# A change to a kernel

A Trainium2 kernel in raw Bass. Each change is traced through the code before it is run; then its result is given, and at the end why.

## The inputs

From the reference program:

~~~python
D_MODEL = 1024
BATCH = 1
SEQ = 128
DEPTH = 2
DEC_BATCH = 1
DEC_SEQ = 128
PAST_LEN = 128
GRID_W = 64
MIX_WIDTH = D_MODEL
DA_HEADS = 4
DA_QK = 64
DA_V = 2 * DA_QK
DA_WIDTH = DA_HEADS * DA_V
NA_HEADS = 4
NA_DIM = 64
NA_WIDTH = NA_HEADS * NA_DIM
NA_ROWS = 8
NA_COLS = 16
NA_QBLOCK = 16
NA_KBAND = 2 * NA_COLS
POOL_WINDOWS = (2, 4, 8, 16)
POOL_CH = 64
POOL_WIDTH = len(POOL_WINDOWS) * POOL_CH
IN_COLS = 3 * DA_WIDTH + 3 * NA_WIDTH + POOL_WIDTH
ROPE_THETA = 10000.0
Q_BLOCK = 128
N_EXPERTS = 64
TOP_K = 8
N_GROUPS = 8
TOPK_GROUPS = 4
EXPERT_DIM = 256
SHARED_DIM = 256
ROUTED_SCALE = 2.5
EPS = 1e-6
NEG = -1e30
kernel_name = 'hybrid_diffattn_natten_pool_moe_prefix_step'
_drawn_inputs = setup_inputs
def setup_inputs(seed: int = 0) -> dict:
    key = jax.random.key(seed)
    ks = iter(jax.random.split(key, 40))
    D = D_MODEL
    def nrm(shape, s):
        return jax.random.normal(next(ks), shape, jnp.float32) * s
    return {
        'x_prompt': nrm((BATCH, SEQ, D), 1.0),
        'x_sample': nrm((DEC_BATCH, DEC_SEQ, D), 1.0),
        'cache_diff_k': nrm((DEC_BATCH, DEPTH, PAST_LEN, DA_HEADS, 2 * DA_QK), 1.0),
        'cache_diff_v': nrm((DEC_BATCH, DEPTH, PAST_LEN, DA_HEADS, DA_V), 1.0),
        'cache_na_k': nrm((DEC_BATCH, DEPTH, PAST_LEN, NA_HEADS, NA_DIM), 1.0),
        'cache_na_v': nrm((DEC_BATCH, DEPTH, PAST_LEN, NA_HEADS, NA_DIM), 1.0),
        'c': nrm((DEC_BATCH, D), 1.0),
        'c_ctx': nrm((D,), 1.0),
        'w_ada': nrm((DEPTH, D, 6 * D), 0.5 * D ** -0.5),
        'b_ada': nrm((DEPTH, 6 * D), 0.02),
        'g_pre_mix': 1.0 + nrm((DEPTH, D), 0.02),
        'g_post_mix': 1.0 + nrm((DEPTH, D), 0.02),
        'g_pre_ffn': 1.0 + nrm((DEPTH, D), 0.02),
        'g_post_ffn': 1.0 + nrm((DEPTH, D), 0.02),
        'w_in': nrm((DEPTH, D, IN_COLS), D ** -0.5),
        'w_out': nrm((DEPTH, MIX_WIDTH, D), MIX_WIDTH ** -0.5),
        'diff_lambda': nrm((DEPTH, 4, DA_QK), 0.1),
        'g_diff': 1.0 + nrm((DEPTH, DA_V), 0.02),
        'na_bias': nrm((DEPTH, NA_HEADS, 2 * NA_ROWS - 1, 2 * NA_COLS - 1), 0.1),
        'pool_w': nrm((DEPTH, len(POOL_WINDOWS), POOL_CH, POOL_CH), POOL_CH ** -0.5),
        'pool_scale': 1.0 + nrm((DEPTH, POOL_WIDTH), 0.02),
        'w_router': nrm((DEPTH, D, N_EXPERTS), D ** -0.5),
        'b_router': nrm((DEPTH, N_EXPERTS), 0.01),
        'w_gate': nrm((DEPTH, N_EXPERTS, D, EXPERT_DIM), D ** -0.5),
        'w_up': nrm((DEPTH, N_EXPERTS, D, EXPERT_DIM), D ** -0.5),
        'w_down': nrm((DEPTH, N_EXPERTS, EXPERT_DIM, D), EXPERT_DIM ** -0.5),
        'ws_gate': nrm((DEPTH, D, SHARED_DIM), D ** -0.5),
        'ws_up': nrm((DEPTH, D, SHARED_DIM), D ** -0.5),
        'ws_down': nrm((DEPTH, SHARED_DIM, D), SHARED_DIM ** -0.5),
    }
def setup_inputs(seed=0):
    import zlib
    import numpy as np
    out = dict(_drawn_inputs(seed))
    spreads = {}
    factors = {'g_post_ffn': 3.71, 'na_bias': 5.89, 'pool_scale': 3.372}
    for name, (base, spread) in spreads.items():
        noise = np.random.default_rng([zlib.crc32(name.encode()), seed]).standard_normal(out[name].shape)
        drawn = base * np.exp(spread * noise) if base else spread * noise
        out[name] = __import__('jax').numpy.asarray(drawn.astype(out[name].dtype))
    for name, factor in factors.items():
        out[name] = (out[name] * factor).astype(out[name].dtype)
    return out
~~~

## The kernel

This version passes the check below. Parts that the changes do not touch are left out, as marked.

~~~python
import math
from contextlib import ExitStack
import numpy as np
import concourse.bass as bass
from concourse import mybir
D = 1024
DEPTH = 2
T = 128
NG = 2
PAST = 128
P = 128
KT = D // P
DA_H, DA_QK, DA_V = 4, 64, 128
DA_W = DA_H * DA_V
NA_H, NA_DIM = 4, 64
NA_W = NA_H * NA_DIM
NA_ROWS, NA_COLS, GRID_W = 8, 16, 64
WINDOWS = (2, 4, 8, 16)
POOL_CH = 64
IN_COLS = 3 * DA_W + 3 * NA_W + len(WINDOWS) * POOL_CH
NA_AT = 3 * DA_W
POOL_AT = NA_AT + 3 * NA_W
N_EXP, F = 64, 256
FT = F // P
N_EXP_GROUPS, TOP_GROUPS = 8, 4
ROUTED_SCALE = 2.5
EPS = 1e-6
NEG = -1e30
HALF = 512
SLOTS = 64
PAIRS = N_EXP // 2
ROUNDS = NG * T // SLOTS
VISITS = PAIRS * ROUNDS
NULL = VISITS
BIG = 3e38
ADA = 6
ITEM = 12288
GU, DN = 4096, 8192
BLOCK, RING = 4096, 6
QUARTER = D // 4
BCAST = NG * 4
EARLY = 2
ADA_IN_ATTENTION = (((2, 1), (2, 1)), ((1, 0), (1, 0)))
ADA_AFTER_OUT = (1, 1)
def ada_order(layer):
    out = [("ada", layer, i, a) for i in range(3 if layer else EARLY, ADA) for a in range(2)]
    if layer + 1 < DEPTH:
        out += [("ada", layer + 1, i, a) for i in range(3) for a in range(2)]
    return out
def blocks_before_experts(layer):
    first = [("ada", 0, i, a) for i in range(EARLY) for a in range(2)] if layer == 0 else []
    ada = ada_order(layer)
    n = len(ada) - 2 * ADA_AFTER_OUT[layer]
    assert n == 2 * sum(sum(g) for g in ADA_IN_ATTENTION[layer])
    def split(name, parts):
        return [b for k in range(parts) for b in ((name, k), ("hi", name, k))]
    return first + [("spare", 0), ("spare", 1)] + split("in", 5) + ada[:n] + split("out", 2) + ada[n:] + [("shared_gu",), ("shared_dn",)]
STATIC = [blocks_before_experts(l) for l in range(DEPTH)]
FIRST_BLOCK = [sum(len(b) for b in STATIC[:l]) for l in range(DEPTH)]
SPLIT = [(l, b[1:]) for l, blocks in enumerate(STATIC) for b in blocks if b[0] == "hi"]
VECTORS = [b for blocks in STATIC for b in blocks if b[0] == "ada"]
PAIR_AT = [(FIRST_BLOCK[l] + len(STATIC[l])) % RING for l in range(DEPTH)]
assert all(p % 3 == 0 for p in PAIR_AT)
def const_layout():
    at, where = 0, {}
    for name, n in (("ident", P), ("cos", 64), ("sin", 32), ("band", 4 * P), ("before", 64),
                    ("slot", SLOTS), ("row", 1), ("visit", VISITS), ("earlier", P), ("minus_half", 4)):
        where[name] = (at, n)
        at += n
    return where, at
def program(nc, io):
    f32, f32r, bf16, i32 = mybir.dt.float32, mybir.dt.float32r, mybir.dt.bfloat16, mybir.dt.int32
    ALU, ACT, AX = mybir.AluOpType, mybir.ActivationFunctionType, mybir.AxisListType
# ... lines 74 to 76 left out
    def sb(name, shape, dt=f32, at=None):
        size = int(np.prod(shape[1:])) * (2 if dt == bf16 else 4)
        size = (size + 31) // 32 * 32
        start = cursor[0] if at is None else at
        if at is None:
            cursor[0] += size
        assert start + size <= 229344, (name, start + size)
        return nc.alloc_sbuf_tensor_at(name, shape, dt, offset=start)
    W = sb("weights", [P, 2 * ITEM])
# ... lines 86 to 106 left out
    earlier = sb("earlier", [P, P], bf16)
    ones = sb("ones", [P, P], bf16)
    ident16 = sb("ident16", [P, P], bf16)
# ... lines 110 to 112 left out
    U = sb("U", [P, NG, IN_COLS])
# ... lines 114 to 131 left out
    def comb_of(g):
        K = T * (1 + g)
        return U[:, g, 0:DA_H * K].rearrange("p (h k) -> p h k", h=DA_H)
    cursor[0] = shared_region
    x3 = sb("x_parts", [P, NG, 3, KT, P], bf16)
    xgT_at = cursor[0]
    xgT = sb("gathered", [P, 2, KT, P])
    pick = sb("pick", [P, 2, NG, 2 * SLOTS + 8], bf16)
# ... lines 140 to 147 left out
    RK = sb("slot_of", [P, NG, 2 * (VISITS + 1)])
# ... lines 149 to 180 left out
    C = {k: const[:, a:a + n] for k, (a, n) in where.items()}
    ident = C["ident"]
    ctx = ExitStack()
    with ctx:
        PS = ctx.enter_context(nc.psum_tensor("PS", [P, 8, HALF], f32))
        def sem(name):
            return ctx.enter_context(nc.semaphore(name))
# ... lines 188 to 214 left out
        LOOP = ("picked", "ga_mm", "xg_a", "xg_d", "gu_mm", "silu_done", "hid_done", "ht_mm", "hidT_done",
                "put_mm", "slots_done", "down_mm", "yhi_done", "ylo_done", "sc_mm",
                "gu_in0", "gu_in1", "dn_in0", "dn_in1")
        L = [{n: sem(f"{n}_{l}") for n in LOOP} for l in range(DEPTH)]
        block = ctx.enter_context(nc.Block())
        def rows(w):
            return w.rearrange("(p j) n -> p (j n)", p=P)
        def pair_at(l, buf):
            return (PAIR_AT[l] + 3 * buf) % RING * BLOCK
        def use_block(engine, layer, what):
            k = next(FIRST_BLOCK[l] + b.index(what) for l, b in enumerate(STATIC) if what in b and layer in (None, l))
            at = ring_of(k)
            engine.wait_ge(block_in[at], 16 * loads_of(k))
            return W[:, at * BLOCK:(at + 1) * BLOCK]
        def ring_of(k):
            return k % RING
        def loads_of(k):
            every = [b for layer in STATIC for b in layer]
            return sum({"shared_gu": 2, "hi": 0, "spare": 0}.get(every[m][0], 1) for m in range(k % RING, k + 1, RING))
        def block_done(engine, k):
# ... lines 235 to 249 left out
            else:
                engine.wait_ge(shd_mm, l + 1)
        def split_block(l, name, part):
            m = SPLIT.index((l, (name, part)))
            k = FIRST_BLOCK[l] + STATIC[l].index((name, part))
            at, hi = ring_of(k) * BLOCK, ring_of(k + 1) * BLOCK
            return m, k, W[:, at:at + BLOCK], Wr[:, at:at + BLOCK], Wr[:, hi:hi + BLOCK]
        def load_pair(sp, l, buf, expert, names=("w_gate", "w_up", "w_down")):
            at = pair_at(l, buf)
            gu = W[:, at:at + 2 * GU].rearrange("p (e g n) -> p e g n", e=2, g=2)
            dn = W[:, at + DN:at + ITEM].rearrange("p (e n) -> p e n", e=2)
            for name in names:
                dst, done = {"w_gate": (gu[:, :, 0, :], "gu_in"), "w_up": (gu[:, :, 1, :], "gu_in"), "w_down": (dn, "dn_in")}[name]
                src = io[name][l, bass.ds(expert, 2), :, :].rearrange("e (p j) n -> p e (j n)", p=P)
                sp.dma_start(dst, src).then_inc(L[l][f"{done}{buf}"], 16)
        @block.sync
        def _(sp):
            sp.dma_start(c_in[:, 0, :], io["c_ctx"].rearrange("(p j) -> p j", p=P)).then_inc(c_loaded, 16)
            sp.dma_start(c_in[:, 1, :], io["c"][0, :].rearrange("(p j) -> p j", p=P)).then_inc(c_loaded, 16)
            for l in range(DEPTH):
                for m, what in enumerate(STATIC[l]):
                    k = FIRST_BLOCK[l] + m
                    at = ring_of(k)
                    if l and m in (0, 5):
                        sp.wait_ge(*((L[l - 1]["gu_mm"], count) if m == 0 else (L[l - 1]["down_mm"], count * 2)))
                        sp.sem_inc(sp_passed, 1)
                    if what[0] in ("hi", "spare"):
# ... lines 277 to 280 left out
                    def cols(name, layer, a, n):
                        return io[name][layer].rearrange("(p j) n -> p j n", p=P)[:, :, a:a + n]
# ... lines 283 to 309 left out
                with sp.Fori(2, count, 2) as i:
                    for b in range(2):
                        visit = sp.value_load(visits[0:1, bass.ds(i + b, 1)], min_val=0, max_val=NULL)
                        expert = sp.snap((visit & (PAIRS - 1)) * 2)
                        sp.wait_ge(L[l]["gu_mm"], i + (b - 1))
                        sp.sem_inc(sp_passed, 1)
                        load_pair(sp, l, b, expert, ("w_gate", "w_up"))
# ... lines 317 to 325 left out
        def _(pool):
            broadcasts, steps = [0], [0]
            def idle():
                if broadcasts[0]:
                    pool.wait_ge(bcast, broadcasts[0])
                if steps[0]:
                    pool.wait_ge(pool_step, steps[0])
            def step(ins):
                ins.then_inc(pool_step, 1)
                steps[0] += 1
            def broadcast(part, k):
                idle()
                for g in range(NG):
                    for q in range(4):
                        nc.gpsimd.partition_broadcast(mb[:, k, g, q * QUARTER:(q + 1) * QUARTER],
                                                      modv[32 * q:32 * q + 1, 3 * part + k, g, :]).then_inc(bcast, 1)
                        broadcasts[0] += 1
            def root(q):
                idle()
                for g in range(NG):
                    pool.wait_ge(squares, NG * q + g + 1)
                    step(nc.gpsimd.tensor_scalar(rstd[:, g:g + 1], ss[:, g:g + 1], EPS, None, ALU.add))
                    pool.wait_ge(pool_step, steps[0])
                    nc.gpsimd.tensor_tensor(rstd[:, g:g + 1], rstd[:, g:g + 1], C["minus_half"][:, 0:1], ALU.pow).then_inc(rstd_ready, 1)
                pool.wait_ge(rstd_ready, NG * (q + 1))
            def root_of_heads(n):
                idle()
                pool.wait_ge(oa_ms, n)
                nc.gpsimd.tensor_tensor(rstd[:, 4:8], rstd[:, 4:8], C["minus_half"], ALU.pow).then_inc(oa_rstd, 1)
                pool.wait_ge(oa_rstd, n)
# ... lines 356 to 362 left out
            for l in range(DEPTH):
                def small(dst, src):
                    pool.dma_start(dst, src).then_inc(small_in, 16)
# ... lines 366 to 375 left out
                small(lam4[:, :, :], io["diff_lambda"][l].partition_broadcast(P))
                pool.dma_start(wr[:, :, :], rows(io["w_router"][l]).rearrange("p (j e) -> p j e", j=KT)).then_inc(router_in, 16)
                pool.dma_start(brt[:, :], io["b_router"][l].partition_broadcast(P)).then_inc(router_in, 16)
                pool.wait_ge(u_d, 5 * l + 2)
# ... lines 380 to 427 left out
        def _(pe):
            mm = nc.tensor.matmul
            def transpose_rows(g, banks):
                for j in range(KT):
                    src = h[:, g, :].rearrange("t (p j) -> t j p", j=KT)[:, j, :]
                    last = nc.tensor.transpose(PS[:, banks + j // 4, (j % 4) * P:(j % 4 + 1) * P], src, ident)
                last.then_inc(tr_mm, 1)
            def hT_wait(r, g):
                pe.wait_ge(hT_a, NG * r + g + 1)
                pe.wait_ge(hT_d, NG * r + g + 1)
            def attention(l, g):
                n = NG * l + g + 1
                K = T * (1 + g)
# ... lines 441 to 470 left out
                def other_scores():
                    for hh in range(NA_H // 2):
                        for par in range(2):
                            r0 = 64 * par
                            col = hh * K
                            last = mm(PS[:, 5 + par, col:col + T], qkT[r0:r0 + 64, 8 + hh, :], qkT[r0:r0 + 64, 10 + hh, :], start=True, stop=True)
                            if g:
                                last = mm(PS[:, 5 + par, col + T:col + K], qkT[r0:r0 + 64, 8 + hh, :], cacheT[r0:r0 + 64, 4 + hh, :], start=True, stop=True)
                    last.then_inc(ns_mm, 1)
# ... lines 480 to 520 left out
                last.then_inc(npv_mm, 1)
            def split_product(l, name, part, r, banks, done):
                m, k, _, lo, hi = split_block(l, name, part)
                pe.wait_ge(w_high, m + 1)
# ... lines 525 to 541 left out
            last_in = {}
            def modulate(halves, bank):
                if bank in last_in:
                    pe.wait_ge(mod_ready, last_in[bank])
                started[0] += 1
                last_in[bank] = started[0]
# ... lines 548 to 556 left out
            def modulation(l, n, banks):
                for k in range(n):
                    modulate([pending[l].pop(0) for _ in range(2)], banks[k])
# ... lines 560 to 562 left out
            for l in range(DEPTH):
                S = L[l]
# ... lines 565 to 599 left out
                for g in range(NG):
                    for j in range(KT):
                        last = mm(PS[:, 7, g * N_EXP:(g + 1) * N_EXP], hT[:, j, g, :], wr[:, j, :], start=j == 0, stop=j == KT - 1)
                last.then_inc(rlog_mm, 1)
                wsg = use_block(pe, l, ("shared_gu",)).rearrange("p (g j n) -> p g j n", g=2, j=KT)
                for g in range(NG):
                    for j in range(KT):
                        last = mm(PS[:, 4 + g, :].rearrange("p (a n) -> p a n", a=2), hT[:, j, g, :], wsg[:, :, j, :],
                                  start=j == 0, stop=j == KT - 1)
                    last.then_inc(sh_mm, 1)
                    if g == 0:
                        pe.wait_ge(mask_ready, l + 1)
                        mm(PS[:, 7, 128:192], earlier[:, :], maskb[:, 0, :], start=True, stop=True)
                        mm(PS[:, 7, 192:256], earlier[:, :], maskb[:, 1, :], start=True, stop=False)
                        mm(PS[:, 7, 192:256], ones[:, :], maskb[:, 0, :], start=False, stop=True)
                        mm(PS[:, 7, 256:320], ones[:, :], maskb[:, 0, :], start=True, stop=False)
                        mm(PS[:, 7, 256:320], ones[:, :], maskb[:, 1, :], start=False, stop=True).then_inc(rank_mm, 1)
                pe.wait_ge(sh_hid, NG * (l + 1))
                for g in range(NG):
                    for j in range(FT):
                        src = shid[:, g, :].rearrange("t (p j) -> t j p", j=FT)[:, j, :]
                        last = nc.tensor.transpose(PS[:, 6, (2 * g + j) * P:(2 * g + j + 1) * P], src, ident)
                last.then_inc(sht_mm, 1)
                pe.wait_ge(item_ready, l + 1)
                mm(PS[0:1, 7, 320:448], item[:, 0:1], ident, start=True, stop=True).then_inc(item_mm, 1)
                pe.wait_ge(shT_ready, l + 1)
                wsd = use_block(pe, l, ("shared_dn",))
                for g in range(NG):
                    for n in range(2):
                        for j in range(FT):
                            last = mm(PS[:, 2 * g + n, :], shT[:, g, j, :],
                                      wsd[:, j * D + n * HALF:j * D + (n + 1) * HALF],
                                      start=j == 0, stop=j == FT - 1, skip_group_check=True)
                last.then_inc(shd_mm, 1)
                def gather(u, half):
                    for j in range(4):
                        jj = 4 * half + j
                        for g in range(NG):
                            for part in range(3):
                                last = mm(PS[:, 5, j * P:(j + 1) * P], x3[:, g, part, jj, :], pick[:, u % 2, g, 0:P],
                                          start=(g, part) == (0, 0), stop=(g, part) == (1, 2), skip_group_check=True)
                    last.then_inc(S["ga_mm"], 1)
                def scatter_prep(u):
                    for g in range(NG):
                        nc.tensor.transpose(PS[:, 6, 64 * g:64 * (g + 1)].bitcast(bf16), pick[:, u % 2, g, 0:P], ident16[:, :])
                    for g in range(NG):
                        last = mm(PS[:, 6, 128:134], pick[:, u % 2, g, 0:P], pick[:, u % 2, g, P:P + 6],
                                  start=g == 0, stop=g == NG - 1, skip_group_check=True)
                    last.then_inc(S["put_mm"], 1)
                def scatter(u):
                    for g in range(NG):
                        for part, y in enumerate((yhi, ylo)):
                            for n in range(2):
                                last = mm(PS[:, 2 * g + n, :], put[:, u % 2, g * T:(g + 1) * T], y[:, n * HALF:(n + 1) * HALF],
                                          start=False, stop=False, skip_group_check=True)
                    last.then_inc(S["sc_mm"], 1)
                def gate_up(b, js):
                    w = W[:, pair_at(l, b):pair_at(l, b) + 2 * GU].rearrange("p (e g j n) -> p e g j n", e=2, g=2, j=KT)
                    for j in js:
                        for e in range(2):
                            last = mm(PS[64 * e:64 * e + 64, 4, :].rearrange("p (a n) -> p a n", a=2),
                                      xgT[:, b, j, 64 * e:64 * e + 64], w[:, e, :, j, :],
                                      start=j == 0, stop=j == KT - 1, skip_group_check=True)
                    return last
                def visit(i, b):
                    pe.wait_ge(S[f"gu_in{b}"], i * 16 + 32)
                    pe.wait_ge(S["xg_a"], i + (b + 1))
                    pe.wait_ge(S["xg_d"], i + (b + 1))
                    pe.wait_ge(S["ylo_done"], i * 2 + (2 * b + 2))
                    gate_up(b, range(4))
                    pe.wait_ge(S["xg_a"], i + (b + 2))
                    gather(b + 1, 1)
                    gate_up(b, range(4, KT)).then_inc(S["gu_mm"], 1)
                    pe.wait_ge(S["slots_done"], i + (b + 1))
                    scatter(b + 1)
                    scatter_prep(b + 1)
                    pe.wait_ge(S["hid_done"], i + (b + 1))
                    for j in range(FT):
                        src = hid[:, :].rearrange("t (p j) -> t j p", j=FT)[:, j, :]
                        last = nc.tensor.transpose(PS[:, 7, j * P:(j + 1) * P], src, ident)
                    last.then_inc(S["ht_mm"], 1)
                    pe.wait_ge(S["hidT_done"], i + (b + 1))
                    pe.wait_ge(S["slots_done"], i + (b + 2))
                    pe.wait_ge(S[f"dn_in{b}"], i * 8 + 16)
                    w = W[:, pair_at(l, b) + DN:pair_at(l, b) + ITEM].rearrange("p (e j n) -> p e j n", e=2, j=FT)
                    for n, bank in enumerate((6, 4)):
                        for j in range(FT):
                            for e in range(2):
                                last = mm(PS[64 * e:64 * e + 64, bank, :], hidT[:, j, 64 * e:64 * e + 64],
                                          w[:, e, j, n * HALF:(n + 1) * HALF], start=j == 0, stop=j == FT - 1,
                                          skip_group_check=True)
                        last.then_inc(S["down_mm"], 1)
                    pe.wait_ge(S["picked"], i + (b + 3))
                    pe.wait_ge(S["xg_d"], i + (b + 2))
                    gather(b, 0)
                pe.wait_ge(x3_ready, NG * (l + 1))
                pe.wait_ge(table_ready, l + 1)
                pe.wait_ge(shT_ready, l + 1)
                count = pe.value_load(n_visits[0:1, 0:1], min_val=PAIRS, max_val=VISITS)
                pe.wait_ge(S["picked"], 1)
                gather(0, 0)
                scatter_prep(0)
                pe.wait_ge(S["xg_a"], 1)
                gather(0, 1)
                pe.wait_ge(S["picked"], 2)
                pe.wait_ge(S["xg_d"], 1)
                gather(1, 0)
                with pe.Fori(0, count, 2) as i:
                    for b in range(2):
                        visit(i, b)
                pe.wait_ge(S["ylo_done"], count * 2 + 2)
                scatter(1)
                pe.wait_ge(S["sc_mm"], count + 1)
                mm(PS[0:1, 7, 0:1], ident[:, 0:1], ident[:, 0:1], start=True, stop=True).then_inc(acc_done, 1)
        @block.scalar
        def _(act):
            run = nc.scalar.activation
            def rows_out(r):
                for g in range(NG):
                    act.wait_ge(tr_mm, NG * r + g + 1)
                    run(hT[:, 0:4, g, :], PS[:, 2 * g, :].rearrange("p (j t) -> p j t", j=4), ACT.Copy).then_inc(hT_a, 1)
            def high_rows(r):
                for g in range(NG):
                    act.wait_ge(tr_mm, NG * r + g + 1)
                    for b in range(2):
                        last = run(hThi[:, 4 * b:4 * b + 4, g, :], PS[:, 2 * g + b, :].rearrange("p (j t) -> p j t", j=4), ACT.Copy)
                    last.then_inc(hT_a, 1)
            def high_weights(l, name, part):
                m, k, w, _, hi = split_block(l, name, part)
                if k + 1 - RING >= FIRST_BLOCK[l]:
                    block_done(act, k + 1 - RING)
                act.wait_ge(block_in[ring_of(k)], 16 * loads_of(k))
                run(hi, w, ACT.Copy).then_inc(w_high, 1)
            def norm_squares(src, ready=None, count=0):
                for g in range(NG):
                    if ready is not None:
                        act.wait_ge(ready, count + g + 1)
                    run(h[:, g, :], src(g), ACT.Square, scale=D ** -0.5, accum_out=ss[:, g:g + 1]).then_inc(squares, 1)
            def attention(l, g):
                n = NG * l + g + 1
                K, nb = T * (1 + g), 1 + g
                act.wait_ge(qk_mm, n)
                run(qkT[:, 0:4, :], PS[:, 0, :].rearrange("p (k t) -> p k t", k=4), ACT.Copy)
                run(qkT[:, 8:12, :], PS[:, 2, :].rearrange("p (k t) -> p k t", k=4), ACT.Copy).then_inc(qk_a, 1)
                act.wait_ge(pt_mm, n)
                run(pooledT, PS[:, 2, 0:256].rearrange("p (w t) -> p w t", w=2), ACT.Copy).then_inc(pt_ready, 1)
                act.wait_ge(sd_max, n)
                if g == 0:
                    act.wait_ge(rope_done, l + 1)
                for k in range(8):
                    src = PS[:, 3 + k // 4, (k % 4) * K:(k % 4 + 1) * K] if g == 0 else PS[:, 3 + k // 2, (k % 2) * K:(k % 2 + 1) * K]
                    last = run(probs[:, k, 0:K], src, ACT.Exp, bias=nm[:, k:k + 1], scale=DA_QK ** -0.5, accum_out=rs[:, k:k + 1])
                last.then_inc(sd_exp, 1)
                act.wait_ge(wt_mm, n)
                run(wT[:, 0:4, :], PS[:, 0, :].rearrange("p (k t) -> p k t", k=4), ACT.Copy).then_inc(wt_a, 1)
                act.wait_ge(ns_max, n)
                for k in range(NA_H):
# ... lines 757 to 760 left out
                act.wait_ge(pv_mm, n)
                run(sq, PS[:, 2, :], ACT.Square).then_inc(oa_sq, 1)
                act.wait_ge(nwt_mm, n)
                run(wT[:, 0:4, :], PS[:, 3, :].rearrange("p (k t) -> p k t", k=4), ACT.Copy).then_inc(nwt_a, 1)
            act.wait_ge(c_loaded, 32)
            run(silu_c[:, :, :], c_in[:, :, :], ACT.Silu).then_inc(c_silu, 1)
            for l in range(DEPTH):
                S = L[l]
# ... lines 769 to 776 left out
                act.wait_ge(lam_e_in, l + 1)
                run(nlam[:, 2:4], nlam[:, 2:4], ACT.Exp).then_inc(lam_e, 1)
                for n in range(5):
                    act.wait_ge(u_mm, 10 * l + 2 * n + 1)
                    run(U[:, 0, n * HALF:(n + 1) * HALF], PS[:, (4 + 2 * n) % 8, :], ACT.Copy).then_inc(u_a, 1)
                    if n < 3:
                        high_weights(l, "in", n + 2)
                act.wait_ge(ct_mm, l + 1)
                run(cacheT[:, 0:4, :], PS[:, 6, :].rearrange("p (k t) -> p k t", k=4), ACT.Copy)
                run(cacheT[:, 4:6, :], PS[:, 7, 0:256].rearrange("p (k t) -> p k t", k=2), ACT.Copy).then_inc(ct_ready, 1)
                attention(l, 0)
                attention(l, 1)
# ... lines 789 to 794 left out
                rows_out(3 * l + 2)
                act.wait_ge(rlog_mm, l + 1)
                run(s_[:, :, :], PS[:, 7, 0:NG * N_EXP].rearrange("p (g e) -> p g e", g=NG), ACT.Sigmoid).then_inc(s_ready, 1)
                act.wait_ge(kv_out, 64 * (l + 1))
                for g in range(NG):
                    run(x3[:, g, 0, :, :], h[:, g, :].rearrange("t (p j) -> t j p", j=KT), ACT.Copy).then_inc(x_hi, 1)
                for g in range(NG):
                    act.wait_ge(sh_mm, NG * l + g + 1)
                    run(ssilu[:, g, :], PS[:, 4 + g, 0:F], ACT.Sigmoid).then_inc(sh_silu, 1)
                for g in range(NG):
                    act.wait_ge(x_rest, NG * l + g + 1)
                    run(x3[:, g, 1, :, :], h[:, g, :].rearrange("t (p j) -> t j p", j=KT), ACT.Copy).then_inc(x_mid, 1)
                act.wait_ge(sht_mm, l + 1)
                run(shT[:, :, :, :], PS[:, 6, :].rearrange("p (g j t) -> p g j t", g=NG, j=FT), ACT.Copy).then_inc(shT_ready, 1)
                def gathered(b, half):
                    return xgT[:, b, 4 * half:4 * half + 4, :], PS[:, 5, :].rearrange("p (j s) -> p j s", j=4)
                act.wait_ge(table_ready, l + 1)
                run(silu[:, 0:P], ident, ACT.Silu).then_inc(act_step, 1)
                act.wait_ge(act_step, l + 1)
                count = act.value_load(n_visits[0:1, 0:1], min_val=PAIRS, max_val=VISITS)
                act.wait_ge(S["ga_mm"], 1)
                run(*gathered(0, 0), ACT.Copy).then_inc(S["xg_a"], 1)
                act.wait_ge(S["ga_mm"], 3)
                run(*gathered(1, 0), ACT.Copy).then_inc(S["xg_a"], 1)
                with act.Fori(0, count, 2) as i:
                    for b in range(2):
                        act.wait_ge(S["gu_mm"], i + (b + 1))
                        run(silu[:, :], PS[:, 4, 0:F], ACT.Silu).then_inc(S["silu_done"], 1)
                        act.wait_ge(S["ht_mm"], i + (b + 1))
                        run(hidT[:, :, :], PS[:, 7, 0:F].rearrange("p (j s) -> p j s", j=FT), ACT.Copy).then_inc(S["hidT_done"], 1)
                        for n, bank in enumerate((6, 4)):
                            act.wait_ge(S["down_mm"], i * 2 + (2 * b + n + 1))
                            run(yhi[:, n * HALF:(n + 1) * HALF], PS[:, bank, :], ACT.Copy).then_inc(S["yhi_done"], 1)
                        act.wait_ge(S["ga_mm"], i * 2 + (2 * b + 5))
                        run(*gathered(b, 0), ACT.Copy).then_inc(S["xg_a"], 1)
                act.wait_ge(acc_done, l + 1)
                norm_squares(lambda g: PS[:, 2 * g:2 * g + 2, :].rearrange("p a n -> p (a n)"))
        @block.vector
        def _(dve):
            v = nc.vector
            steps = [0]
            def step(ins):
                ins.then_inc(dve_step, 1)
                steps[0] += 1
            def settled():
                dve.wait_ge(dve_step, steps[0])
            def rows_out(r):
                for g in range(NG):
                    dve.wait_ge(tr_mm, NG * r + g + 1)
                    v.tensor_copy(hT[:, 4:8, g, :], PS[:, 2 * g + 1, :].rearrange("p (j t) -> p j t", j=4)).then_inc(hT_d, 1)
            def low_rows(r):
                for g in range(NG):
                    dve.wait_ge(hT_a, NG * r + g + 1)
                    for b in range(2):
                        js = slice(4 * b, 4 * b + 4)
                        last = v.tensor_tensor(hTlo[:, js, g, :], PS[:, 2 * g + b, :].rearrange("p (j t) -> p j t", j=4),
                                               hThi[:, js, g, :].bitcast(f32), ALU.subtract)
                    last.then_inc(hT_d, 1)
            def low_weights(l, name, part):
                m, _, w, lo, hi = split_block(l, name, part)
                dve.wait_ge(w_high, m + 1)
                v.tensor_tensor(lo, w, hi.bitcast(f32), ALU.subtract).then_inc(w_low, 1)
            vectors = [0]
            def finish_vector(bank):
                m = vectors[0]
                vectors[0] += 1
# ... lines 861 to 866 left out
                dve.wait_ge(ada_mm, 2 * m + 2)
                step(v.tensor_tensor(raw[:, :], PS[:, bank, 0:QUARTER], vec[:, 0, :], ALU.add))
                settled()
                if i % 3:
                    step(v.scalar_tensor_tensor(raw[:, :], raw[:, :], float(i % 3 == 1), vec[:, 1, :], ALU.add, ALU.mult))
                    settled()
                for g in range(NG):
                    last = v.stream_shuffle(modv[:, i, g, :], raw[:, :], [16 * g + ADA * layer + i] * 32)
                last.then_inc(mod_ready, 1)
            def pre_norm(q, bcasts):
                for g in range(NG):
                    dve.wait_ge(rstd_ready, NG * q + g + 1)
                    dve.wait_ge(bcast, bcasts)
                    step(v.scalar_tensor_tensor(h[:, g, :], x[:, g, :], rstd[:, g:g + 1], mb[:, 1, g, :], ALU.mult, ALU.mult))
                    settled()
                    v.tensor_tensor(h[:, g, :], h[:, g, :], mb[:, 0, g, :], ALU.add).then_inc(h_ready, 1)
            def post_norm(q, src, bcasts):
                for g in range(NG):
                    dve.wait_ge(rstd_ready, NG * q + g + 1)
                    dve.wait_ge(bcast, bcasts)
                    step(v.scalar_tensor_tensor(h[:, g, :], src(g), rstd[:, g:g + 1], mb[:, 2, g, :], ALU.mult, ALU.mult))
                    settled()
                    v.tensor_tensor(x[:, g, :], x[:, g, :], h[:, g, :], ALU.add).then_inc(resid, 1)
            def attention(l, g):
                n = NG * l + g + 1
# ... lines 892 to 936 left out
                settled()
                v.tensor_scalar(rstd[:, 4:8], ss[:, 4:8], 1.0 / DA_V, EPS, ALU.mult, ALU.add).then_inc(oa_ms, 1)
                if ADA_IN_ATTENTION[l][g][1] > 0:
                    finish_vector(7)
# ... lines 941 to 956 left out
            v.tensor_copy(cb[:, :, :, :],
                          silu_c[:, :, :].rearrange("p g j -> p j g").unsqueeze(3).to_broadcast([P, KT, NG, 16])).then_inc(c_cols, 1)
            dve.wait_ge(const_in, 16)
            v.tensor_copy(earlier[:, :], C["earlier"]).then_inc(consts16, 1)
            v.tensor_copy(ident16[:, :], ident).then_inc(consts16, 1)
            v.memset(ones[:, :], 1.0).then_inc(consts16, 1)
            for bank in range(EARLY):
                finish_vector(bank)
            for l in range(DEPTH):
                S = L[l]
# ... lines 967 to 973 left out
                settled()
                v.tensor_reduce(nlam[:, 2:4], pairs[:, :, 0, :], AX.X, ALU.add).then_inc(lam_e_in, 1)
                dve.wait_ge(lam_e, l + 1)
                step(v.tensor_tensor(nlam[:, 1:2], nlam[:, 3:4], nlam[:, 2:3], ALU.subtract))
# ... lines 978 to 1050 left out
                for g in range(NG):
                    dve.wait_ge(x_hi, NG * l + g + 1)
                    blocks = h[:, g, :].rearrange("t (p j) -> t j p", j=KT)
                    v.tensor_tensor(blocks, blocks, x3[:, g, 0, :, :], ALU.subtract).then_inc(x_rest, 1)
                def shared_hidden(g):
                    dve.wait_ge(sh_silu, NG * l + g + 1)
                    step(v.tensor_tensor(ssilu[:, g, :], PS[:, 4 + g, 0:F], ssilu[:, g, :], ALU.mult))
                    settled()
                    v.tensor_tensor(shid[:, g, :], PS[:, 4 + g, F:2 * F], ssilu[:, g, :], ALU.mult).then_inc(sh_hid, 1)
                shared_hidden(0)
                dve.wait_ge(rank_mm, l + 1)
                step(v.scalar_tensor_tensor(rk[:, :, :], PS[:, 7, 128:256].rearrange("p (g e) -> p g e", g=NG), 1000.0,
                                            maskf[:, :, :], ALU.add, ALU.mult))
                step(v.tensor_reduce(nmx[:, :], PS[:, 7, 256:320].rearrange("p (a b) -> p a b", b=2), AX.X, ALU.max))
                step(v.memset(RK[:, :, 2 * VISITS:], -1000.0))
                settled()
                for r in range(ROUNDS):
                    step(v.tensor_scalar(RK[:, :, r * N_EXP:(r + 1) * N_EXP], rk[:, :, :], -1000.0 - SLOTS * r, None, ALU.add))
                    step(v.tensor_scalar(act_[:, r * PAIRS:(r + 1) * PAIRS], nmx[:, :], SLOTS * r - 0.5, None, ALU.is_gt))
                settled()
                step(v.tensor_tensor_scan(incl[:, :], ones[:, :], act_[:, :], 0.0, ALU.mult, ALU.add))
                settled()
                step(v.tensor_tensor(pos[:, :], incl[:, :], act_[:, :], ALU.subtract))
# ... lines 1074 to 1078 left out
                settled()
                step(v.tensor_reduce(item[:, 2:3], pos[:, :], AX.X, ALU.add))
                settled()
                v.tensor_tensor(item[:, 0:1], item[:, 1:2], item[:, 2:3], ALU.add).then_inc(item_ready, 1)
                shared_hidden(1)
                for g in range(NG):
                    dve.wait_ge(x_mid, NG * l + g + 1)
                    blocks = h[:, g, :].rearrange("t (p j) -> t j p", j=KT)
                    v.tensor_tensor(x3[:, g, 2, :, :], blocks, x3[:, g, 1, :, :], ALU.subtract).then_inc(x3_ready, 1)
                step(v.tensor_scalar(n_visits[0:1, 0:1], incl[0:1, VISITS - 1:VISITS], 1.0, None, ALU.add))
                settled()
                step(v.tensor_scalar(n_visits[0:1, 0:1], n_visits[0:1, 0:1], 1, 1, ALU.logical_shift_right, ALU.logical_shift_left))
# ... lines 1091 to 1095 left out
                for n in range(2):
                    v.memset(ylo[:, n * HALF:(n + 1) * HALF].bitcast(f32), 0.0).then_inc(S["ylo_done"], 1)
                dve.wait_ge(item_mm, l + 1)
                step(v.tensor_copy(visits[0:1, 0:VISITS], PS[0:1, 7, 320:448]))
                settled()
                v.sem_inc(table_ready, 1)
                def choose(u, visit):
                    slots = RK[:, :, bass.ds(visit * 2, 2)].unsqueeze(3).to_broadcast([P, NG, 2, SLOTS])
                    iota = C["slot"].unsqueeze(1).unsqueeze(1).to_broadcast([P, NG, 2, SLOTS])
                    v.tensor_tensor(pick[:, u % 2, :, 0:P].rearrange("p g (e s) -> p g e s", e=2), iota, slots, ALU.is_equal)
                    pair = visit & (PAIRS - 1)
                    v.tensor_copy(pick[:, u % 2, :, P:P + 6],
                                  G3[:, :, :, :].rearrange("p g e k -> p g (e k)")[:, :, bass.ds(pair * 6, 6)]).then_inc(S["picked"], 1)
                def slots_of(u):
                    v.tensor_copy(put[:, u % 2, :].rearrange("p (g t) -> p g t", g=NG),
                                  PS[:, 6, 0:128].rearrange("p (g t) -> p g t", g=NG).bitcast(bf16))
                    for e in range(2):
                        last = v.tensor_reduce(slot_gate[64 * e:64 * e + 64, u % 2:u % 2 + 1],
                                               PS[64 * e:64 * e + 64, 6, 128 + 3 * e:131 + 3 * e], AX.X, ALU.add)
                    last.then_inc(S["slots_done"], 1)
                count = dve.value_load(n_visits[0:1, 0:1], min_val=PAIRS, max_val=VISITS)
                choose(0, 0)
                choose(1, 1)
                dve.wait_ge(S["put_mm"], 1)
                slots_of(0)
                dve.wait_ge(S["ga_mm"], 2)
                v.tensor_copy(xgT[:, 0, 4:8, :], PS[:, 5, :].rearrange("p (j s) -> p j s", j=4)).then_inc(S["xg_d"], 1)
                with dve.Fori(0, count, 2) as i:
                    for b in range(2):
                        visit = dve.value_load(visits[0:1, bass.ds(i + (b + 2), 1)], min_val=0, max_val=NULL)
                        dve.wait_ge(S["ga_mm"], i * 2 + (2 * b + 4))
                        v.tensor_copy(xgT[:, 1 - b, 4:8, :], PS[:, 5, :].rearrange("p (j s) -> p j s", j=4)).then_inc(S["xg_d"], 1)
                        dve.wait_ge(S["silu_done"], i + (b + 1))
                        dve.wait_ge(S["slots_done"], i + (b + 1))
                        v.scalar_tensor_tensor(hid[:, :], PS[:, 4, F:2 * F], slot_gate[:, b:b + 1], silu[:, :], ALU.mult, ALU.mult)\
                            .then_inc(S["hid_done"], 1)
                        dve.wait_ge(S["put_mm"], i + (b + 2))
                        slots_of(b + 1)
                        choose(b, visit)
                        for n, bank in enumerate((6, 4)):
                            dve.wait_ge(S["yhi_done"], i * 2 + (2 * b + n + 1))
                            cols = slice(n * HALF, (n + 1) * HALF)
                            v.tensor_tensor(ylo[:, cols], PS[:, bank, :], yhi[:, cols].bitcast(f32), ALU.subtract).then_inc(S["ylo_done"], 1)
                post_norm(4 * l + 3, lambda g: PS[:, 2 * g:2 * g + 2, :].rearrange("p a n -> p (a n)"), BCAST * ADA * (l + 1))
OUTPUTS = (("y_prompt", (1, T, D)), ("y_sample", (1, T, D)), ("new_diff_k", (1, DEPTH, T, DA_H, 2 * DA_QK)),
           ("new_diff_v", (1, DEPTH, T, DA_H, DA_V)), ("new_na_k", (1, DEPTH, T, NA_H, NA_DIM)),
           ("new_na_v", (1, DEPTH, T, NA_H, NA_DIM)))
PASSED = ("x_prompt", "x_sample", "cache_diff_k", "cache_diff_v", "cache_na_k", "cache_na_v", "c", "c_ctx", "w_ada",
          "w_in", "w_out", "diff_lambda", "g_diff", "pool_w", "pool_scale", "w_router", "b_router",
          "w_gate", "w_up", "w_down", "ws_gate", "ws_up", "ws_down")
def constants():
    where, n = const_layout()
    out = np.zeros((P, n), np.float32)
    def put(name, a):
        at, m = where[name]
        out[:, at:at + m] = np.asarray(a, np.float32).reshape(P, m)
# ... lines 1152 to 1169 left out
    put("earlier", t[:, None] < t[None, :])
    return out
def bias_grid(na_bias):
    t = np.arange(T)
    r, c = t // GRID_W, t % GRID_W
    start = np.clip(c - NA_COLS // 2, 0, GRID_W - NA_COLS)
    inside = (c[None, :] >= start[:, None]) & (c[None, :] < start[:, None] + NA_COLS)
    off_r = r[None, :] - r[:, None] + NA_ROWS - 1
    off_c = np.clip(c[None, :] - c[:, None] + NA_COLS - 1, 0, 2 * NA_COLS - 2)
    grid = na_bias[:, :, off_r, off_c]
    grid = np.where(inside, grid, np.float32(NEG))[:, [0, 2, 1, 3]]
    return np.ascontiguousarray(grid.transpose(0, 2, 1, 3))
def kernel(**inputs):
    import concourse.bacc as bacc
# ... lines 1184 to 1197 left out
    io = {k: nc.dram_tensor(f"in_{k}", v.shape, mybir.dt.from_np(v.dtype), kind="ExternalInput").ap() for k, v in arrays.items()}
    for name, shape in OUTPUTS:
        io[name] = nc.dram_tensor(f"out_{name}", shape, mybir.dt.float32, kind="ExternalOutput").ap()
# ... lines 1201 to 1204 left out
~~~

## The check

Each version is built for the chip and then run in the instruction-level simulator with its race detector on. The run must end, and the outputs must be finite and agree with the reference within bounds. A version can fail by a data race, a semaphore race, a deadlock, NaN or inf, wrong values, a read of memory that it has not written, or a refusal by the build. The simulator fills memory that was never written with NaN and refuses most reads of bytes that still belong to an earlier tile.

## Change 1, to the kernel above

~~~diff
--- before.py
+++ after.py
@@ -636,14 +636,14 @@
                         jj = 4 * half + j
                         for g in range(NG):
                             for part in range(3):
-                                last = mm(PS[:, 5, j * P:(j + 1) * P], x3[:, g, part, jj, :], pick[:, u % 2, g, 0:P],
+                                last = mm(PS[:, 5 + half, j * P:(j + 1) * P], x3[:, g, part, jj, :], pick[:, u % 2, g, 0:P],
                                           start=(g, part) == (0, 0), stop=(g, part) == (1, 2), skip_group_check=True)
                     last.then_inc(S["ga_mm"], 1)
                 def scatter_prep(u):
                     for g in range(NG):
-                        nc.tensor.transpose(PS[:, 6, 64 * g:64 * (g + 1)].bitcast(bf16), pick[:, u % 2, g, 0:P], ident16[:, :])
+                        nc.tensor.transpose(PS[:, 4, 64 * g:64 * (g + 1)].bitcast(bf16), pick[:, u % 2, g, 0:P], ident16[:, :])
                     for g in range(NG):
-                        last = mm(PS[:, 6, 128:134], pick[:, u % 2, g, 0:P], pick[:, u % 2, g, P:P + 6],
+                        last = mm(PS[:, 4, 128:134], pick[:, u % 2, g, 0:P], pick[:, u % 2, g, P:P + 6],
                                   start=g == 0, stop=g == NG - 1, skip_group_check=True)
                     last.then_inc(S["put_mm"], 1)
                 def scatter(u):
@@ -653,57 +653,51 @@
                                 last = mm(PS[:, 2 * g + n, :], put[:, u % 2, g * T:(g + 1) * T], y[:, n * HALF:(n + 1) * HALF],
                                           start=False, stop=False, skip_group_check=True)
                     last.then_inc(S["sc_mm"], 1)
-                def gate_up(b, js):
+                def gate_up(b):
                     w = W[:, pair_at(l, b):pair_at(l, b) + 2 * GU].rearrange("p (e g j n) -> p e g j n", e=2, g=2, j=KT)
-                    for j in js:
+                    for j in range(KT):
                         for e in range(2):
                             last = mm(PS[64 * e:64 * e + 64, 4, :].rearrange("p (a n) -> p a n", a=2),
                                       xgT[:, b, j, 64 * e:64 * e + 64], w[:, e, :, j, :],
                                       start=j == 0, stop=j == KT - 1, skip_group_check=True)
-                    return last
+                    last.then_inc(S["gu_mm"], 1)
                 def visit(i, b):
                     pe.wait_ge(S[f"gu_in{b}"], i * 16 + 32)
                     pe.wait_ge(S["xg_a"], i + (b + 1))
                     pe.wait_ge(S["xg_d"], i + (b + 1))
+                    pe.wait_ge(S["slots_done"], i + (b + 1))
+                    gate_up(b)
+                    pe.wait_ge(S["picked"], i + (b + 2))
                     pe.wait_ge(S["ylo_done"], i * 2 + (2 * b + 2))
-                    gate_up(b, range(4))
-                    pe.wait_ge(S["xg_a"], i + (b + 2))
-                    gather(b + 1, 1)
-                    gate_up(b, range(4, KT)).then_inc(S["gu_mm"], 1)
-                    pe.wait_ge(S["slots_done"], i + (b + 1))
-                    scatter(b + 1)
-                    scatter_prep(b + 1)
+                    for half in range(2):
+                        gather(b + 1, half)
                     pe.wait_ge(S["hid_done"], i + (b + 1))
                     for j in range(FT):
                         src = hid[:, :].rearrange("t (p j) -> t j p", j=FT)[:, j, :]
                         last = nc.tensor.transpose(PS[:, 7, j * P:(j + 1) * P], src, ident)
                     last.then_inc(S["ht_mm"], 1)
+                    scatter(b + 1)
+                    scatter_prep(b + 1)
                     pe.wait_ge(S["hidT_done"], i + (b + 1))
-                    pe.wait_ge(S["slots_done"], i + (b + 2))
+                    pe.wait_ge(S["xg_a"], i + (b + 2))
+                    pe.wait_ge(S["xg_d"], i + (b + 2))
                     pe.wait_ge(S[f"dn_in{b}"], i * 8 + 16)
                     w = W[:, pair_at(l, b) + DN:pair_at(l, b) + ITEM].rearrange("p (e j n) -> p e j n", e=2, j=FT)
-                    for n, bank in enumerate((6, 4)):
+                    for n, bank in enumerate((6, 5)):
                         for j in range(FT):
                             for e in range(2):
                                 last = mm(PS[64 * e:64 * e + 64, bank, :], hidT[:, j, 64 * e:64 * e + 64],
                                           w[:, e, j, n * HALF:(n + 1) * HALF], start=j == 0, stop=j == FT - 1,
                                           skip_group_check=True)
                         last.then_inc(S["down_mm"], 1)
-                    pe.wait_ge(S["picked"], i + (b + 3))
-                    pe.wait_ge(S["xg_d"], i + (b + 2))
-                    gather(b, 0)
                 pe.wait_ge(x3_ready, NG * (l + 1))
                 pe.wait_ge(table_ready, l + 1)
                 pe.wait_ge(shT_ready, l + 1)
                 count = pe.value_load(n_visits[0:1, 0:1], min_val=PAIRS, max_val=VISITS)
                 pe.wait_ge(S["picked"], 1)
-                gather(0, 0)
+                for half in range(2):
+                    gather(0, half)
                 scatter_prep(0)
-                pe.wait_ge(S["xg_a"], 1)
-                gather(0, 1)
-                pe.wait_ge(S["picked"], 2)
-                pe.wait_ge(S["xg_d"], 1)
-                gather(1, 0)
                 with pe.Fori(0, count, 2) as i:
                     for b in range(2):
                         visit(i, b)
@@ -807,26 +801,24 @@
                 act.wait_ge(sht_mm, l + 1)
                 run(shT[:, :, :, :], PS[:, 6, :].rearrange("p (g j t) -> p g j t", g=NG, j=FT), ACT.Copy).then_inc(shT_ready, 1)
                 def gathered(b, half):
-                    return xgT[:, b, 4 * half:4 * half + 4, :], PS[:, 5, :].rearrange("p (j s) -> p j s", j=4)
+                    return xgT[:, b, 4 * half:4 * half + 4, :], PS[:, 5 + half, :].rearrange("p (j s) -> p j s", j=4)
                 act.wait_ge(table_ready, l + 1)
                 run(silu[:, 0:P], ident, ACT.Silu).then_inc(act_step, 1)
                 act.wait_ge(act_step, l + 1)
                 count = act.value_load(n_visits[0:1, 0:1], min_val=PAIRS, max_val=VISITS)
                 act.wait_ge(S["ga_mm"], 1)
                 run(*gathered(0, 0), ACT.Copy).then_inc(S["xg_a"], 1)
-                act.wait_ge(S["ga_mm"], 3)
-                run(*gathered(1, 0), ACT.Copy).then_inc(S["xg_a"], 1)
                 with act.Fori(0, count, 2) as i:
                     for b in range(2):
                         act.wait_ge(S["gu_mm"], i + (b + 1))
                         run(silu[:, :], PS[:, 4, 0:F], ACT.Silu).then_inc(S["silu_done"], 1)
+                        act.wait_ge(S["ga_mm"], i * 2 + (2 * b + 3))
+                        run(*gathered(1 - b, 0), ACT.Copy).then_inc(S["xg_a"], 1)
                         act.wait_ge(S["ht_mm"], i + (b + 1))
                         run(hidT[:, :, :], PS[:, 7, 0:F].rearrange("p (j s) -> p j s", j=FT), ACT.Copy).then_inc(S["hidT_done"], 1)
-                        for n, bank in enumerate((6, 4)):
+                        for n, bank in enumerate((6, 5)):
                             act.wait_ge(S["down_mm"], i * 2 + (2 * b + n + 1))
                             run(yhi[:, n * HALF:(n + 1) * HALF], PS[:, bank, :], ACT.Copy).then_inc(S["yhi_done"], 1)
-                        act.wait_ge(S["ga_mm"], i * 2 + (2 * b + 5))
-                        run(*gathered(b, 0), ACT.Copy).then_inc(S["xg_a"], 1)
                 act.wait_ge(acc_done, l + 1)
                 norm_squares(lambda g: PS[:, 2 * g:2 * g + 2, :].rearrange("p a n -> p (a n)"))
         @block.vector
@@ -1108,10 +1100,10 @@
                                   G3[:, :, :, :].rearrange("p g e k -> p g (e k)")[:, :, bass.ds(pair * 6, 6)]).then_inc(S["picked"], 1)
                 def slots_of(u):
                     v.tensor_copy(put[:, u % 2, :].rearrange("p (g t) -> p g t", g=NG),
-                                  PS[:, 6, 0:128].rearrange("p (g t) -> p g t", g=NG).bitcast(bf16))
+                                  PS[:, 4, 0:128].rearrange("p (g t) -> p g t", g=NG).bitcast(bf16))
                     for e in range(2):
                         last = v.tensor_reduce(slot_gate[64 * e:64 * e + 64, u % 2:u % 2 + 1],
-                                               PS[64 * e:64 * e + 64, 6, 128 + 3 * e:131 + 3 * e], AX.X, ALU.add)
+                                               PS[64 * e:64 * e + 64, 4, 128 + 3 * e:131 + 3 * e], AX.X, ALU.add)
                     last.then_inc(S["slots_done"], 1)
                 count = dve.value_load(n_visits[0:1, 0:1], min_val=PAIRS, max_val=VISITS)
                 choose(0, 0)
@@ -1119,20 +1111,20 @@
                 dve.wait_ge(S["put_mm"], 1)
                 slots_of(0)
                 dve.wait_ge(S["ga_mm"], 2)
-                v.tensor_copy(xgT[:, 0, 4:8, :], PS[:, 5, :].rearrange("p (j s) -> p j s", j=4)).then_inc(S["xg_d"], 1)
+                v.tensor_copy(xgT[:, 0, 4:8, :], PS[:, 6, :].rearrange("p (j s) -> p j s", j=4)).then_inc(S["xg_d"], 1)
                 with dve.Fori(0, count, 2) as i:
                     for b in range(2):
                         visit = dve.value_load(visits[0:1, bass.ds(i + (b + 2), 1)], min_val=0, max_val=NULL)
-                        dve.wait_ge(S["ga_mm"], i * 2 + (2 * b + 4))
-                        v.tensor_copy(xgT[:, 1 - b, 4:8, :], PS[:, 5, :].rearrange("p (j s) -> p j s", j=4)).then_inc(S["xg_d"], 1)
                         dve.wait_ge(S["silu_done"], i + (b + 1))
                         dve.wait_ge(S["slots_done"], i + (b + 1))
                         v.scalar_tensor_tensor(hid[:, :], PS[:, 4, F:2 * F], slot_gate[:, b:b + 1], silu[:, :], ALU.mult, ALU.mult)\
                             .then_inc(S["hid_done"], 1)
+                        dve.wait_ge(S["ga_mm"], i * 2 + (2 * b + 4))
+                        v.tensor_copy(xgT[:, 1 - b, 4:8, :], PS[:, 6, :].rearrange("p (j s) -> p j s", j=4)).then_inc(S["xg_d"], 1)
                         dve.wait_ge(S["put_mm"], i + (b + 2))
                         slots_of(b + 1)
                         choose(b, visit)
-                        for n, bank in enumerate((6, 4)):
+                        for n, bank in enumerate((6, 5)):
                             dve.wait_ge(S["yhi_done"], i * 2 + (2 * b + n + 1))
                             cols = slice(n * HALF, (n + 1) * HALF)
                             v.tensor_tensor(ylo[:, cols], PS[:, bank, :], yhi[:, cols].bitcast(f32), ALU.subtract).then_inc(S["ylo_done"], 1)
~~~

### Trace

1. Hunks in the diff's order.
 - `gather` writes bank `5 + half` instead of 5. `scatter_prep` writes bank 4, columns 0:134, instead of 6.
 - `gate_up(b)` runs all eight `j` and increments `gu_mm` itself.
 - `visit` is reordered: gate_up, both gathers of the next visit, hid transposes, scatter, scatter_prep, then down into banks (6, 5). The trailing `gather(b, 0)` and its waits go, and so does the `slots_done` wait for i+b+2 before down.
 - The PE prelude keeps only `gather(0, 0..1)` and `scatter_prep(0)`.
 - ScalarE: `gathered` reads `5 + half`; the second prelude copy goes; the loop copy moves after silu with `gathered(1 - b, 0)`; yhi reads (6, 5).
 - VectorE: `slots_of` reads bank 4, the xgT copies read bank 6, the copy moves behind hid, and ylo reads (6, 5).
 - No SBUF tensor is added or resized. Below, u = i + b.

2. Do the `ga_mm` counts match? The prelude gives 2. Visit u adds `gather(u+1, 0)` → 2u+3 and `gather(u+1, 1)` → 2u+4. ScalarE waits `i * 2 + (2 * b + 3)` and VectorE waits `i * 2 + (2 * b + 4)`. For u=0 these are 3 and 4; for u=1, 5 and 6; for u=40, 83 and 84; for the last u=count-1, 2count+1 and 2count+2, which is the total. The prelude waits of 1 and 2 also fit. Each count names the right bank.

3. Do `xg_a` and `xg_d` match? Each gets 1 in the prelude and one per visit, so after visit u's copy each is u+2. `gate_up` of u waits for u+1 on both: at u=0, 1; at u=1, 2. Down waits for u+2, which this visit's gathers make reachable. Destination parity: visit u fills `xgT[:, 1 - b]`, and visit u+1 reads it as its own `b`. The old contents of that half were last read by gate_up(u-1), earlier on PE than the gather whose `ga_mm` is waited on. The Trainium skill's TensorE page says matmuls start and complete in program order, so the overwrite is ordered.

4. Is `pick` ready and not overwritten early? `picked` is 2 after the prelude, and choose in visit u makes it u+3. `gather(b + 1, half)` needs choose number u+1, so count u+2; the line waits `i + (b + 2)`. At u=0 that is 2; at u=1 it is 3, supplied by visit 0's `choose(b, visit)`. Overwriting `pick[u%2]` in visit u follows `put_mm >= u+2`. Its readers, the gathers and scatter_prep of u, ran in visit u-1 or the prelude. scatter_prep(u+1) reads the other parity, whose choose is already covered by the gather wait. Both directions are closed.

5. Bank 4 now carries two different products. Can gate_up overwrite slot data before it is read, or the reverse?
 - Prelude: `scatter_prep(0)` gives put_mm=1, `slots_of(0)` reads bank 4 and gives slots_done=1, and `gate_up` at u=0 follows `wait_ge(S["slots_done"], i + (b + 1))` = 1.
 - Visit u: ScalarE reads 0:F after gu_mm; VectorE reads F:2F after silu_done and raises hid_done.
 - PE waits hid_done >= u+1 before the transposes, hence before `scatter_prep(b + 1)` rewrites bank 4. Both readers are finished, ScalarE through silu_done.
 - VectorE waits put_mm >= u+2, `slots_of(u+1)` gives slots_done = u+2, and visit u+1's gate_up waits for exactly that. No two engines meet in bank 4.

6. Accumulation bits in bank 4: gate_up uses `start=j == 0` for each 64-partition half, covering all 512 columns, and the halves occupy separate quadrants. The gate_up group is closed before scatter_prep. There the two transposes come first, then a new 128:134 group with start at g=0 and one continuation. Clearing bits leaves the transposed data in place, as the PSUM page says. The bf16 transposes cover whole aligned words (128 elements from column 0 or 64). Legal and numerically right.

7. Banks 5 and 6: do gather and down collide with readers? Gather(u+1) follows `ylo_done >= 2u+2`: two memsets plus two per earlier visit, so both ylo reads of down(u-1), and the yhi reads before them, are finished. Down follows xg_a and xg_d >= u+2, so gather data has been copied out of 5 and 6. The down order 6 then 5 matches `enumerate((6, 5))` on both readers: at down_mm=2u+1 ScalarE reads 6 while PE writes 5; VectorE reads 6 only after yhi_done. While ScalarE reads bank 5 after 2u+3, PE writes bank 6. First use: bank 6 was read for shT, with shT_ready waited on. Bank 5's shared readers precede `x3_ready`: ScalarE's through sh_silu, VectorE's in its order. Ordered.

8. Bits in bank 5: each `j` block starts with (0, 0), clearing the bank's bits while the earlier blocks are complete, so nothing later accumulates into them. Bank 6 behaves alike.

9. Scatter moved later: it reads put[(u-1)%2], yhi and ylo of u-1. The ylo_done >= 2u+2 wait comes before the gathers. put of u-1 is covered by slots_done >= u+1. put is rewritten only by slots_of(u+1) after put_mm >= u+2, whose matmul follows scatter on PE. yhi is rewritten after down_mm 2u+1, also later on PE. At u=0 `put[:, 1]` and yhi must already hold data; their initialisation is not among the printed lines (1091 to 1095 are left out), but the earlier version's first `scatter(1)` also came before any `slots_of(1)`, so this reliance is not new.

10. The removed `slots_done >= u+2` wait guarded the old bank 6 against down. Bank 6 no longer holds slot data, and step 5's wait guards bank 4. The removed `xg_a >= 2` before `gather(1, 1)` guarded the single bank 5, now split; nothing is left open.

11. hid, silu, hidT: VectorE rewrites hid after silu_done(u+1), which follows gate_up(u), later on PE than the previous transposes. silu is rewritten after gu_mm, past the earlier hid_done wait. hidT is rewritten after ht_mm, past the earlier down. Bank 7 is rewritten after the previous visit's hidT_done. slot_gate's two columns alternate and are read under slots_done.

12. Is there a cycle? PE's gather waits only on visit u-1's VectorE work. hid needs silu, which needs gate_up. VectorE's copy needs the gathers, before PE's hid wait; hid comes first on VectorE, so neither blocks the other. ScalarE's copy precedes hidT, and its gather precedes the transposes. put_mm comes before PE's hidT wait. Down needs only results already reachable. With u=0: gate_up, silu, hid, gathers, copies, transposes, scatter_prep, hidT and slots_of, down, yhi, ylo, then u=1. It runs through.

13. Exit: `ylo_done >= 2count+2` is reached at the last ylo and places bank 4's last slots_of earlier on VectorE. xg waits covered the extra gather. sc_mm reaches count+1; count is even, so `scatter(1)` uses the last visit's parity. gu_mm and down_mm totals, which the loader uses, are unchanged. Any use of ga_mm or xg_a in left-out lines cannot be seen.

14. Weighing: no fault was found. The riskiest new access is gate_up writing bank 4 over slot data; it is closed by `pe.wait_ge(S["slots_done"], i + (b + 1))` ahead of it and by the hid_done wait ahead of scatter_prep. The forecast is that the version passes, with some doubt left for the unprinted lines.

Verdict before the run: it passes the check (chance of passing: 92 in 100).

### Result

The version passed the check. It also gave the right result on a Trainium2 chip.

## Why change 1 passed

A near version failed with a data race:

~~~text
PsumBankConflict: PSUM bank conflict (core 0): Activation READ(PS) and the earlier PE WRITE(PS) both use PSUM bank 7, partitions 0-31, and nothing orders them: the earlier instruction is PE instruction #982 and engine Activation is only synchronized with PE instructions through #970.
Prior Instruction I-1860 :  PE Matmult out=[dt.float32@PS_set+3968:[[4096, 128], [1, 6]]] in=[dt.bfloat16@pick_91_set+536:[[544, 128], [1, 6]], dt.bfloat16@pick_91_set+408:[[544, 128], [1, 128]]] start_tensor_calc=False stop_tensor_calc=True tile_size=(128, 128) tile_position=(0, 0)  update:S[put_mm_0]++1
[cut]
~~~

From that version to this one:

~~~diff
--- before.py
+++ after.py
@@ -642,7 +642,7 @@
                 def scatter_prep(u):
                     for g in range(NG):
-                        nc.tensor.transpose(PS[:, 7, F + 64 * g:F + 64 * (g + 1)].bitcast(bf16), pick[:, u % 2, g, 0:P], ident16[:, :])
+                        nc.tensor.transpose(PS[:, 4, 64 * g:64 * (g + 1)].bitcast(bf16), pick[:, u % 2, g, 0:P], ident16[:, :])
                     for g in range(NG):
-                        last = mm(PS[:, 7, F + 128:F + 134], pick[:, u % 2, g, 0:P], pick[:, u % 2, g, P:P + 6],
+                        last = mm(PS[:, 4, 128:134], pick[:, u % 2, g, 0:P], pick[:, u % 2, g, P:P + 6],
                                   start=g == 0, stop=g == NG - 1, skip_group_check=True)
                     last.then_inc(S["put_mm"], 1)
@@ -666,4 +666,5 @@
                     pe.wait_ge(S["xg_a"], i + (b + 1))
                     pe.wait_ge(S["xg_d"], i + (b + 1))
+                    pe.wait_ge(S["slots_done"], i + (b + 1))
                     gate_up(b)
                     pe.wait_ge(S["picked"], i + (b + 2))
@@ -676,5 +677,4 @@
                         last = nc.tensor.transpose(PS[:, 7, j * P:(j + 1) * P], src, ident)
                     last.then_inc(S["ht_mm"], 1)
-                    pe.wait_ge(S["slots_done"], i + (b + 1))
                     scatter(b + 1)
                     scatter_prep(b + 1)
@@ -1101,8 +1101,8 @@
                 def slots_of(u):
                     v.tensor_copy(put[:, u % 2, :].rearrange("p (g t) -> p g t", g=NG),
-                                  PS[:, 7, F:F + 128].rearrange("p (g t) -> p g t", g=NG).bitcast(bf16))
+                                  PS[:, 4, 0:128].rearrange("p (g t) -> p g t", g=NG).bitcast(bf16))
                     for e in range(2):
                         last = v.tensor_reduce(slot_gate[64 * e:64 * e + 64, u % 2:u % 2 + 1],
-                                               PS[64 * e:64 * e + 64, 7, F + 128 + 3 * e:F + 131 + 3 * e], AX.X, ALU.add)
+                                               PS[64 * e:64 * e + 64, 4, 128 + 3 * e:131 + 3 * e], AX.X, ALU.add)
                     last.then_inc(S["slots_done"], 1)
                 count = dve.value_load(n_visits[0:1, 0:1], min_val=PAIRS, max_val=VISITS)
~~~

The rule comes from the Trainium skill's PSUM page, and the message applies it: two engines in one bank and 32-partition quadrant must be ordered, even at disjoint columns.

After the hid transposes raise `ht_mm`, ScalarE copies `PS[:, 7, 0:F]` into `hidT`, while PE goes straight on to `scatter(b + 1)` and `scatter_prep(b + 1)` without waiting for `hidT_done`. In this version those write banks 0 to 3 and bank 4, so the copy has bank 7 to itself. The next transposes into bank 7 come after `pe.wait_ge(S["hidT_done"], i + (b + 1))`.

The near version put the slot products at `PS[:, 7, F + 128:F + 134]`. The message's offset 3968 is 7·512 + 256 + 128, and the write updates `put_mm_0`. The ScalarE read is likely the hidT copy. ScalarE is synchronized through #970 and the write is #982. That gap of 12 matches eight scatter matmuls, two transposes and two slot matmuls after `ht_mm`.

Bank 4 is safe because the `hid_done` wait precedes `scatter_prep`, after ScalarE's silu read and VectorE's hid read. The moved `pe.wait_ge(S["slots_done"], i + (b + 1))` then holds the next `gate_up` until `slots_of` has read the bank. The same version without that moved wait: not run.

The trace in hindsight. The forecast was right. Step 5 decided it: bank 4's readers are finished through `hid_done` before `scatter_prep`, and `slots_done` guards the next `gate_up`. Step 11 closes bank 7 through `hidT_done`, although it does not remark that PE runs scatter work beside the hidT copy, the place where the near version broke. 

Recounted: `ga_mm` is 2u+3 and 2u+4, `xg_a` and `xg_d` reach u+2, `picked` reaches u+3, and `ylo_done` ends at 2count+2.

Step 9 left the first contents of `put` and `yhi` to unprinted lines, and step 13 left other uses of `ga_mm` and `xg_a`. The simulator pass and the right result on the chip show no harm from either in those runs.

To carry over. When a product moves to another PSUM bank, list every engine's reads of that bank that can still be running at the write, disjoint columns included. Find the semaphore wait that puts each read before the write, and the one that holds the bank's next writer until the product is read.
